# Vector-engine ordering at the block turnover: reading the expert sums, restaging x_pair, and the second layer norm

A Trainium2 kernel in raw Bass, reviewed for correctness before it was run.

## The reference

~~~python
import math
import jax, jax.numpy as jnp
from jax import lax
import numpy as np
D_MODEL = 1024
BATCH = 1
SEQ = 1024
DEPTH = 1
ATTN_HEADS = 8
ATTN_KV_HEADS = 2
ATTN_HEAD_DIM = 64
WINDOW = 128
ATTN_BLOCK = 128
ROPE_THETA = 10000.0
DN_HEADS = 4
DN_HEAD_DIM = 128
DN_CONV = 4
DN_CHUNK = 64
ATTN_Q = ATTN_HEADS * ATTN_HEAD_DIM
ATTN_KV = ATTN_KV_HEADS * ATTN_HEAD_DIM
DN_DIM = DN_HEADS * DN_HEAD_DIM
MIX_WIDTH = ATTN_Q + DN_DIM
SPLITS = (ATTN_Q, ATTN_KV, ATTN_KV, DN_DIM, DN_DIM, DN_DIM, DN_HEADS, DN_HEADS, DN_DIM)
IN_WIDTH = ATTN_Q + 2 * ATTN_KV + 4 * DN_DIM + 2 * DN_HEADS
PEER_HEADS = 8
PEER_N_KEYS = 128
PEER_N_EXPERTS = PEER_N_KEYS * PEER_N_KEYS
PEER_QUERY_DIM = 256
PEER_TOPK = 16
PEER_TOKEN_BLOCK = 128
DEEPNORM_ALPHA = (2.0 * DEPTH) ** 0.25
DEEPNORM_BETA = (8.0 * DEPTH) ** -0.25
LN_EPS = 1e-5
RMS_EPS = 1e-6
L2_EPS = 1e-6
NEG_INF = -1e30
kernel_name = 'hymba_swa_sink_gdn_peer_deepnorm'
def layer_norm(x, g, b):
    xf = x.astype(jnp.float32)
    mu = jnp.mean(xf, axis=-1, keepdims=True)
    var = jnp.mean(jnp.square(xf - mu), axis=-1, keepdims=True)
    return ((xf - mu) * lax.rsqrt(var + LN_EPS) * g.astype(jnp.float32) + b.astype(jnp.float32)).astype(x.dtype)
def rope(x, positions):
    half = x.shape[-1] // 2
    inv_freq = ROPE_THETA ** (-jnp.arange(half, dtype=jnp.float32) / half)
    ang = positions.astype(jnp.float32)[..., None] * inv_freq
    cos = jnp.cos(ang)[:, :, None, :]
    sin = jnp.sin(ang)[:, :, None, :]
    xf = x.astype(jnp.float32)
    x1, x2 = xf[..., :half], xf[..., half:]
    return jnp.concatenate([x1 * cos - x2 * sin, x2 * cos + x1 * sin], axis=-1).astype(x.dtype)
def sliding_window_sink_attention(q, k, v, sinks):
    B, T, _, hd = q.shape
    L = ATTN_BLOCK
    nb = T // L
    G = ATTN_HEADS // ATTN_KV_HEADS
    qb = q.reshape(B, nb, L, ATTN_KV_HEADS, G, hd)
    def with_prev(a):
        ab = a.reshape(B, nb, L, ATTN_KV_HEADS, hd)
        prev = jnp.pad(ab[:, :-1], ((0, 0), (1, 0), (0, 0), (0, 0), (0, 0)))
        return jnp.concatenate([prev, ab], axis=2)
    kb, vb = with_prev(k), with_prev(v)
    s = jnp.einsum('bnqhgd,bnkhd->bnhgqk', qb, kb, preferred_element_type=jnp.float32) * (hd ** -0.5)
    blk = jnp.arange(nb)[:, None] * L
    qpos = blk + jnp.arange(L)[None, :]
    kpos = blk - L + jnp.arange(2 * L)[None, :]
    delta = qpos[:, :, None] - kpos[:, None, :]
    allowed = (delta >= 0) & (delta < WINDOW) & (kpos[:, None, :] >= 0)
    s = jnp.where(allowed[None, :, None, None], s, NEG_INF)
    sink_col = jnp.broadcast_to(
        sinks.astype(jnp.float32).reshape(1, 1, ATTN_KV_HEADS, G, 1, 1), s.shape[:-1] + (1,))
    p = jax.nn.softmax(jnp.concatenate([s, sink_col], axis=-1), axis=-1)[..., :-1]
    o = jnp.einsum('bnhgqk,bnkhd->bnqhgd', p.astype(v.dtype), vb)
    return o.reshape(B, T, ATTN_HEADS * hd)
def causal_short_conv(x, w):
    K, C = w.shape
    y = lax.conv_general_dilated(
        x, w[:, None, :].astype(x.dtype), window_strides=(1,), padding=[(K - 1, 0)],
        dimension_numbers=('NWC', 'WIO', 'NWC'), feature_group_count=C)
    return jax.nn.silu(y)
def gated_delta_rule(q, k, v, g, beta):
    B, H, T, dk = q.shape
    dv = v.shape[-1]
    C = DN_CHUNK
    N = T // C
    q = q * (dk ** -0.5)
    q, k, v = (a.reshape(B, H, N, C, a.shape[-1]) for a in (q, k, v))
    g, beta = (a.reshape(B, H, N, C) for a in (g, beta))
    gc = jnp.cumsum(g, axis=-1)
    causal = jnp.tril(jnp.ones((C, C), dtype=bool))
    strict = jnp.tril(jnp.ones((C, C), dtype=bool), -1)
    diff = gc[..., :, None] - gc[..., None, :]
    decay = jnp.where(causal, jnp.exp(jnp.where(causal, diff, 0.0)), 0.0)
    k_beta = k * beta[..., None]
    a_mat = jnp.where(strict, jnp.einsum('bhnid,bhnjd->bhnij', k_beta, k) * decay, 0.0)
    eye = jnp.eye(C, dtype=q.dtype)
    rhs = jnp.concatenate([v * beta[..., None], k_beta * jnp.exp(gc)[..., None]], axis=-1)
    sol = lax.linalg.triangular_solve(eye + a_mat, rhs, left_side=True, lower=True, unit_diagonal=True)
    u, w = sol[..., :dv], sol[..., dv:]
    qk = jnp.einsum('bhnid,bhnjd->bhnij', q, k) * decay
    q_dec = q * jnp.exp(gc)[..., None]
    k_dec = k * jnp.exp(gc[..., -1:] - gc)[..., None]
    g_last = jnp.exp(gc[..., -1])
    def step(S, xs):
        qk_i, qd_i, kd_i, u_i, w_i, gl_i = xs
        v_new = u_i - jnp.einsum('bhid,bhde->bhie', w_i, S)
        o_i = jnp.einsum('bhid,bhde->bhie', qd_i, S) + jnp.einsum('bhij,bhje->bhie', qk_i, v_new)
        S = S * gl_i[..., None, None] + jnp.einsum('bhid,bhie->bhde', kd_i, v_new)
        return S, o_i
    xs = tuple(jnp.moveaxis(a, 2, 0) for a in (qk, q_dec, k_dec, u, w, g_last))
    S0 = jnp.zeros((B, H, dk, dv), q.dtype)
    _, o = lax.scan(step, S0, xs)
    return jnp.moveaxis(o, 0, 2).reshape(B, H, T, dv)
def l2_normalize(a):
    return a * lax.rsqrt(jnp.sum(jnp.square(a), axis=-1, keepdims=True) + L2_EPS)
def hybrid_mixer(x, positions, w_in, attn_sinks, conv_w, a_log, dt_bias, dn_norm_g, w_out):
    B, T, _ = x.shape
    proj = x @ w_in
    offsets = np.cumsum(SPLITS)[:-1].tolist()
    q_a, k_a, v_a, q_d, k_d, v_d, b_d, a_d, z_d = jnp.split(proj, offsets, axis=-1)
    q_a = rope(q_a.reshape(B, T, ATTN_HEADS, ATTN_HEAD_DIM), positions)
    k_a = rope(k_a.reshape(B, T, ATTN_KV_HEADS, ATTN_HEAD_DIM), positions)
    v_a = v_a.reshape(B, T, ATTN_KV_HEADS, ATTN_HEAD_DIM)
    o_attn = sliding_window_sink_attention(q_a, k_a, v_a, attn_sinks)
    qkv = causal_short_conv(jnp.concatenate([q_d, k_d, v_d], axis=-1), conv_w).astype(jnp.float32)
    q_d, k_d, v_d = jnp.split(qkv, 3, axis=-1)
    to_heads = lambda a: jnp.transpose(a.reshape(B, T, DN_HEADS, DN_HEAD_DIM), (0, 2, 1, 3))
    q_d, k_d, v_d = l2_normalize(to_heads(q_d)), l2_normalize(to_heads(k_d)), to_heads(v_d)
    beta = jnp.transpose(jax.nn.sigmoid(b_d.astype(jnp.float32)), (0, 2, 1))
    g = -jnp.exp(a_log.astype(jnp.float32)) * jax.nn.softplus(
        a_d.astype(jnp.float32) + dt_bias.astype(jnp.float32))
    g = jnp.transpose(g, (0, 2, 1))
    o_dn = jnp.transpose(gated_delta_rule(q_d, k_d, v_d, g, beta), (0, 2, 1, 3))
    o_dn = o_dn * lax.rsqrt(jnp.mean(jnp.square(o_dn), axis=-1, keepdims=True) + RMS_EPS)
    o_dn = o_dn * dn_norm_g.astype(jnp.float32) * jax.nn.silu(
        z_d.reshape(B, T, DN_HEADS, DN_HEAD_DIM).astype(jnp.float32))
    o_dn = o_dn.reshape(B, T, DN_DIM).astype(x.dtype)
    return jnp.concatenate([o_attn, o_dn], axis=-1) @ w_out
def peer_ffn(x, w_query, sub_keys, expert_u, expert_v):
    B, T, D = x.shape
    L = PEER_TOKEN_BLOCK
    K = PEER_TOPK
    xt = x.reshape(-1, L, D)
    def one_block(xb):
        q = (xb @ w_query).reshape(L, PEER_HEADS, 2, PEER_QUERY_DIM // 2)
        s = jnp.einsum('lhpd,hpkd->lhpk', q, sub_keys, preferred_element_type=jnp.float32)
        vals, idx = lax.top_k(s, K)
        cand = (vals[..., 0, :, None] + vals[..., 1, None, :]).reshape(L, PEER_HEADS, K * K)
        cidx = (idx[..., 0, :, None] * PEER_N_KEYS + idx[..., 1, None, :]).reshape(L, PEER_HEADS, K * K)
        best, pos = lax.top_k(cand, K)
        expert = jnp.take_along_axis(cidx, pos, axis=-1)
        gate = jax.nn.softmax(best, axis=-1)
        u = expert_u[expert]
        v = expert_v[expert]
        h = jax.nn.gelu(jnp.einsum('ld,lhkd->lhk', xb, u), approximate=False)
        return jnp.einsum('lhk,lhkd->ld', (h * gate).astype(xb.dtype), v)
    return lax.map(one_block, xt).reshape(B, T, D)
def setup_inputs(seed: int = 0) -> dict:
    key = jax.random.key(seed)
    ks = jax.random.split(key, 20)
    f32 = jnp.float32
    nrm = lambda k, shape, std: jax.random.normal(k, shape, f32) * std
    x = nrm(ks[0], (BATCH, SEQ, D_MODEL), 1.0)
    positions = jnp.broadcast_to(jnp.arange(SEQ, dtype=jnp.int32)[None, :], (BATCH, SEQ))
    w_in = nrm(ks[1], (D_MODEL, IN_WIDTH), D_MODEL ** -0.5)
    attn_sinks = nrm(ks[2], (ATTN_HEADS,), 0.5)
    conv_w = nrm(ks[3], (DN_CONV, 3 * DN_DIM), DN_CONV ** -0.5)
    a_log = jnp.log(jax.random.uniform(ks[4], (DN_HEADS,), f32, 1.0, 16.0))
    dt = jnp.exp(jax.random.uniform(ks[5], (DN_HEADS,), f32, math.log(1e-3), math.log(1e-1)))
    dt_bias = dt + jnp.log(-jnp.expm1(-dt))
    dn_norm_g = 1.0 + nrm(ks[6], (DN_HEAD_DIM,), 0.02)
    w_out = nrm(ks[7], (MIX_WIDTH, D_MODEL), MIX_WIDTH ** -0.5 * DEEPNORM_BETA)
    ln1_g = 1.0 + nrm(ks[8], (D_MODEL,), 0.02)
    ln1_b = nrm(ks[9], (D_MODEL,), 0.02)
    peer_w_query = nrm(ks[10], (D_MODEL, PEER_HEADS * PEER_QUERY_DIM), D_MODEL ** -0.5)
    peer_sub_keys = nrm(ks[11], (PEER_HEADS, 2, PEER_N_KEYS, PEER_QUERY_DIM // 2), (PEER_QUERY_DIM // 2) ** -0.5)
    peer_u = nrm(ks[12], (PEER_N_EXPERTS, D_MODEL), D_MODEL ** -0.5)
    peer_v = nrm(ks[13], (PEER_N_EXPERTS, D_MODEL), DEEPNORM_BETA)
    ln2_g = 1.0 + nrm(ks[14], (D_MODEL,), 0.02)
    ln2_b = nrm(ks[15], (D_MODEL,), 0.02)
    return {'x': x, 'positions': positions, 'w_in': w_in, 'attn_sinks': attn_sinks,
            'conv_w': conv_w, 'a_log': a_log, 'dt_bias': dt_bias, 'dn_norm_g': dn_norm_g,
            'w_out': w_out, 'ln1_g': ln1_g, 'ln1_b': ln1_b, 'peer_w_query': peer_w_query,
            'peer_sub_keys': peer_sub_keys, 'peer_u': peer_u, 'peer_v': peer_v,
            'ln2_g': ln2_g, 'ln2_b': ln2_b}
def reference(x, positions, w_in, attn_sinks, conv_w, a_log, dt_bias, dn_norm_g, w_out,
              ln1_g, ln1_b, peer_w_query, peer_sub_keys, peer_u, peer_v, ln2_g, ln2_b):
    h = x
    for _ in range(DEPTH):
        mix = hybrid_mixer(h, positions, w_in, attn_sinks, conv_w, a_log, dt_bias, dn_norm_g, w_out)
        h = layer_norm(DEEPNORM_ALPHA * h + mix, ln1_g, ln1_b)
        ffn = peer_ffn(h, peer_w_query, peer_sub_keys, peer_u, peer_v)
        h = layer_norm(DEEPNORM_ALPHA * h + ffn, ln2_g, ln2_b)
    return h
_drawn_inputs = setup_inputs
def setup_inputs(seed=0):
    import zlib
    import numpy as np
    out = dict(_drawn_inputs(seed))
    spreads = {}
    factors = {'attn_sinks': 8.0, 'dn_norm_g': 3.142, 'ln2_g': 2.875, 'ln2_b': 2.865}
    for name, (base, spread) in spreads.items():
        noise = np.random.default_rng([zlib.crc32(name.encode()), seed]).standard_normal(out[name].shape)
        drawn = base * np.exp(spread * noise) if base else spread * noise
        out[name] = __import__('jax').numpy.asarray(drawn.astype(out[name].dtype))
    for name, factor in factors.items():
        out[name] = (out[name] * factor).astype(out[name].dtype)
    return out
~~~

## The kernel before

This version failed with a data race:

~~~text
RaceCondition: Single-core race (core 0)
WRITE(x_pair) without proper synchronization with prior op READ(x_pair) which is DVE instruction #814, but this WRITE is only synchronized with DVE instructions through #813.
Prior Instruction I-9836 : DVE TensorScalarPtr wait:S[added]>=R[DVE_tmp_9833] out=[dt.float32@oT_set:[[1024, 64], [1, 512]]] in=[dt.float32@x_pair_set:[[2048, 64], [1, 512]], 1.189207115002721, dt.float32@expert_sum0_set:[[512, 64], [1, 512]]] op0=AluOpType.mult reverse0=False op1=AluOpType.add reverse1=False apply_transpose=False is_tensor_scalar_addr=False is_scalar_tensor_tensor=True is_tensor_tensor_scan=False negate_second_output=False 
Current Instruction I-9844 : DVE TensorCopy out=[dt.float32@x_pair_set:[[2048, 64], [1, 1024]]] in=[dt.float32@x1_set:[[1024, 64], [1, 1024]]] 
~~~

Parts that the change does not touch are left out, as marked.

~~~python
import math
from contextlib import ExitStack
import numpy as np
import concourse.bass as bass
from concourse import mybir
from concourse.alu_op_type import AluOpType as ALU
ACT = mybir.ActivationFunctionType
AX = mybir.AxisListType
F32, I32, U32 = mybir.dt.float32, mybir.dt.int32, mybir.dt.uint32
P = 128
SEQ, D = 1024, 1024
NB = SEQ // P
KT = D // P
HEADS, KV, HD = 8, 2, 64
GROUP = HEADS // KV
HALF = HD // 2
DH, DK = 4, 128
CHUNK = 64
TAPS = 4
PH, KEYS, TOPK = 8, 128, 16
LISTS = 2 * PH
SLOTS = PH * TOPK
ALPHA = 2.0 ** 0.25
LN_EPS, RMS_EPS, L2_EPS = 1e-5, 1e-6, 1e-6
NEG = -1e30
LOWEST = -3e38
W = 256
IN_CHUNKS = (HEADS * HD + 2 * KV * HD + 4 * DH * DK) // W
OUT_CHUNKS = D // W
Q_CHUNKS = LISTS * P // W
CHUNKS = IN_CHUNKS + OUT_CHUNKS + Q_CHUNKS
RING = 8
PAIRS = SLOTS // 2
SPAN = P // 2
PART = SLOTS // 4
DIAGS = 4
KEPT = (0, 1, IN_CHUNKS, IN_CHUNKS + 1)
STREAMED = [c for c in range(CHUNKS) if c not in KEPT]
EARLY = 2 + RING * 2 * D // (KT * W)
TWO_PI = (6.28125, 2029.0 / 2 ** 20, 2 * math.pi - 6.28125 - 2029.0 / 2 ** 20)
CONSTS = {}
# ... lines 42 to 48 left out
CONST_COLS = _at
# ... lines 50 to 69 left out
EARLIER = dict(
# ... lines 71 to 75 left out
NEXT_IN = ("more1", "sel1", "rest1", "pick1", "top2", "more2", "sel2", "rest2", "pick2", "top3", "more3")
AFTER_IN = ("sel3", "rest3", "pick3")
OWN = {name: 1 for name in ("top1",) + NEXT_IN + AFTER_IN}
# ... lines 79 to 99 left out
def build(nc, io):
    ctx = ExitStack()
    with ctx:
        def sb(name, cols, dt=F32, parts=P):
            return ctx.enter_context(nc.sbuf_tensor(name, [parts, cols], dt))
        def sem(name):
            return ctx.enter_context(nc.semaphore(name))
        def signal(name, per_block=1, before=0):
            return Signal(sem(name), per_block, before)
        bank = [ctx.enter_context(nc.psum_tensor(f"bank{i}", [P, 512], F32)) for i in range(6)]
        expert_sum = [ctx.enter_context(nc.psum_tensor(f"expert_sum{i}", [P, 512], F32)) for i in range(2)]
        const = sb("const", CONST_COLS)
        C = {k: const[:, a:b] for k, (a, b) in CONSTS.items()}
# ... lines 113 to 125 left out
        LN_ROWS = slice(HD, HD + 8)
# ... lines 127 to 156 left out
        S_BETA, S_EB, S_AX, S_NX, S_MN, S_SP, S_G, S_GC, S_GL, S_EGC, S_BG, S_KD = (4 * i for i in range(12))
        S_MAX, S_NMAX, S_SUM, S_SNK, S_DEN, S_RIN = (48 + 8 * i for i in range(6))
        S_SS, S_VE, S_LN, S_R, S_T = (96 + 4 * i for i in range(5))
        S_LN1, S_OUT = 120, 200
        S_GM, S_GS, S_GR = 160, 168, 176
        S_RT = 184
# ... lines 163 to 257 left out
        added = signal("added", SLOTS, before=RING)
        sums_read = signal("sums_read", 1, before=1)
        out_ready = signal("out_ready", 1, before=1)
        staged = signal("staged", 4)
        stored = signal("stored", 16, before=32)
        DVE_STEPS, ACT_STEPS, LN_STEPS = 94, 6, 7
# ... lines 264 to 274 left out
        A_ROT, A_T = 16, 10
        A_QT = 8
        A_P, A_PT = 0, 4
        A_ATT = 2
        att = arena[:, A_ATT * 512:(A_ATT + 2) * 512]
        A_SQ = 12
# ... lines 281 to 283 left out
        A_Z, A_TT, A_U, A_WT, A_VN = A_N2, A_N2T, A_N4, A_N4T, A_N8
        A_N, A_O = A_UG, A_DD
        A_QP, A_S, A_CAND, A_HOT, A_BEST = 0, 4, 8, 12, 14
# ... lines 287 to 364 left out
        def _(pe):
# ... lines 366 to 618 left out
            def experts(n, last):
                for q in range(taken[0], last):
                    if q == 0:
                        pe.wait_ge(*sums_read.at(n, 0))
                    for j in (2 * q, 2 * q + 1):
                        pe.wait_ge(*gathered[j % RING].at(n, arrived(j)))
# ... lines 625 to 867 left out
        def _(dve):
# ... lines 869 to 883 left out
            dve.memset(conv_in[:, :], 0.0).then_inc(conv_tail.sem, 1)
            for unused in (rows_staged, sums_read, out_ready):
                dve.sem_inc(unused.sem, unused.before)
            dve.wait_ge(setup_in, setup)
# ... lines 888 to 986 left out
                tt(rot[:, :, 0:HALF], rtmp[0], rtmp[1], ALU.subtract).then_inc(roped.sem, 1)
                tt(rot[:, :, HALF:HD], rtmp[2], rtmp[3], ALU.add).then_inc(roped.sem, 1)
                dve.wait_ge(*att_kept.at(n, 0))
                dve.tensor_copy(vrows[:, 1, :], att[:, 640:768])
                mark("rope")
                dve.wait_ge(*gate_exp.at(n, 1))
                then(n, ts(col(S_EB, DH), col(S_EB, DH), 1.0, None, ALU.add))
                then(n, dve.reciprocal(col(S_BETA, DH), col(S_EB, DH)))
                then(n, ts(col(S_AX, DH), col(S_AX, DH), 0.0, None, ALU.max))
                then(n, tt(col(S_SP, DH), col(S_SP, DH), col(S_AX, DH), ALU.add))
                tt(col(S_G, DH), col(S_SP, DH), neg_a[:, :], ALU.mult).then_inc(g_ready.sem, 1)
                mark("gates")
                conv_taps(n, 1)
                mark("taps1")
                for i in range(4):
                    dve.wait_ge(*scored.at(n, i + 1))
                    stt(out=by_head(tile(A_P + i), 2), in0=by_head(bank[2 + i][:, :], 2), scalar=HD ** -0.5,
                        in1=over_heads(mask[:, :], 2), op0=ALU.mult, op1=ALU.add).then_inc(masked.sem, 1)
                dve.wait_ge(*masked.at(n, 4))
                then(n, dve.tensor_reduce(col(S_MAX, HEADS), arena[:, A_P * 512:(A_P + 4) * 512].rearrange("p (h c) -> p h c", h=HEADS),
                                          AX.X, ALU.max))
                then(n, tt(col(S_MAX, HEADS), col(S_MAX, HEADS), sinks[:, :], ALU.max))
                tt(col(S_SNK, HEADS), sinks[:, :], col(S_MAX, HEADS), ALU.subtract)
                ts(col(S_NMAX, HEADS), col(S_MAX, HEADS), -1.0, None, ALU.mult).then_inc(neg_max.sem, 1)
                ts(mask[:, 0:P], mask[:, P:2 * P], -1.0, NEG, ALU.mult, ALU.add)
                mark("scores")
                conv_taps(n, 2)
                mark("taps2")
                conv_taps(n, 3)
                dve.tensor_copy(conv3[:, :, 0:TAPS - 1], conv3[:, :, P:P + TAPS - 1]).then_inc(conv_tail.sem, 1)
                mark("softmax")
                dve.wait_ge(*probs.at(n, 9))
                then(n, tt(col(S_DEN, HEADS), col(S_SUM, HEADS), col(S_SNK, HEADS), ALU.add))
                then(n, dve.reciprocal(col(S_RIN, HEADS), col(S_DEN, HEADS)))
                mark("turn_p")
                dve.wait_ge(*probs_T.at(n, 4))
                dve.wait_ge(*g_ready.at(n, 1))
                tt(by_head(tile(A_UG)), over_heads(C["upto"], DH), over_cols(col(S_G, DH), P), ALU.mult).then_inc(g_ready.sem, 1)
                dve.wait_ge(*att_o.at(n, 1))
                tt(o_cat[:, 0:512].rearrange("p (h c) -> p h c", h=HEADS), bank[4][:, :].rearrange("p (h c) -> p h c", h=HEADS),
                   over_cols(col(S_RIN, HEADS), HD), ALU.mult).then_inc(att_out.sem, 1)
                mark("att_o")
                mark("norms")
                dve.wait_ge(*gc_copied.at(n, 2))
                then(n, tt(by_head(tile(A_DD)), by_head(bank[0][:, :]), over_cols(col(S_GC, DH), P), ALU.subtract))
                ts(tile(A_DI), tile(A_DD), 0.0, None, ALU.max).then_inc(diffs.sem, 1)
                ts(tile(A_DT), tile(A_DD), 0.0, None, ALU.min).then_inc(diffs.sem, 1)
                tt(col(S_BG, DH), col(S_BETA, DH), col(S_EGC, DH), ALU.mult)
                tt(col(S_KD, DH), col(S_GL, DH), col(S_GC, DH), ALU.subtract).then_inc(kd_pre.sem, 1)
                dve.wait_ge(*inv_norms.at(n, 1))
                tt(conv[:, 0:1024], conv[:, 0:1024], tile(A_SQ, 2), ALU.mult).then_inc(qk_normed.sem, 1)
                mark("decay")
                dve.wait_ge(*decays.at(n, 1))
                then(n, tt(by_head(tile(A_DI)), by_head(tile(A_DI)), over_heads(C["strict"], DH), ALU.mult))
                then(n, tt(by_head(tile(A_DI)), by_head(tile(A_DI)), over_cols(col(S_BETA, DH), P), ALU.mult))
                dve.wait_ge(*ktok.at(n, 2))
                tt(tile(A_A), bank[5][:, :], tile(A_DI), ALU.mult).then_inc(a_ready.sem, 1)
                dve.wait_ge(*a_ready.at(n, 1))
                tt(by_head(tile(A_N)), by_head(tile(A_A)), over_heads(C["same16"], DH), ALU.mult)
                dve.wait_ge(*kd_exp.at(n, 1))
                dve.wait_ge(*ktok.at(n, 1))
                tt(by_head(tile(A_KBG)), by_head(bank[3][:, :]), over_cols(col(S_BG, DH), P), ALU.mult).then_inc(scaled.sem, 1)
                tt(by_head(tile(A_KDEC)), by_head(bank[3][:, :]), over_cols(col(S_KD, DH), P), ALU.mult).then_inc(scaled.sem, 1)
                mark("kk")
                dve.wait_ge(*aT.at(n, 1))
                tt(by_head(tile(A_NT)), by_head(bank[0][:, :]), over_heads(C["same16"], DH), ALU.mult).then_inc(nT_ready.sem, 1)
                dve.wait_ge(*nT_ready.at(n, 1))
                stt(out=by_head(tile(A_R)), in0=by_head(tile(A_NT)), scalar=-1.0, in1=over_heads(C["ident"], DH),
                    op0=ALU.mult, op1=ALU.add).then_inc(x0_ready.sem, 1)
                dve.wait_ge(*ktok.at(n, 3))
                tt(by_head(tile(A_VB)), by_head(bank[4][:, :]), over_cols(col(S_BETA, DH), P), ALU.mult).then_inc(scaled.sem, 1)
                mark("aT")
                tt(by_head(tile(A_E32)), by_head(tile(A_A)), over_heads(C["off32"], DH), ALU.mult)
                tt(by_head(tile(A_E64)), by_head(tile(A_A)), over_heads(C["off64"], DH), ALU.mult)
                dve.wait_ge(*decays.at(n, 2))
                then(n, tt(by_head(tile(A_DT)), by_head(tile(A_DT)), over_heads(C["upto"], DH), ALU.mult))
                mark("pow2")
                dve.wait_ge(*prod.at(n, 1))
                tt(tile(A_R), tile(A_R), bank[0][:, :], ALU.add).then_inc(prod_added.sem, 1)
                dve.wait_ge(*ktok.at(n, 4))
                tt(tile(A_QKT), bank[2][:, :], tile(A_DT), ALU.mult).then_inc(scaled.sem, 1)
                tt(tile(A_QDT), conv[:, 0:512], tile(A_EG), ALU.mult).then_inc(scaled.sem, 1)
                mark("pow4")
                for k, b, name in ((1, 3, "pow8"), (2, 4, "prod3")):
                    dve.wait_ge(*prod.at(n, k + 1))
                    dve.wait_ge(*prod_added.at(n, k))
                    tt(tile(A_R), tile(A_R), bank[b][:, :], ALU.add).then_inc(prod_added.sem, 1)
                    mark(name)
                for m, b in enumerate((1, 5)):
                    mark(("turn32", "turn64")[m])
                    dve.wait_ge(*merge.at(n, m + 1))
                    tt(tile(A_R), tile(A_R), bank[b][:, :], ALU.subtract).then_inc(merged.sem, 1)
                    mark(("merge32", "merge64")[m])
                mark("solve")
                bw, bk = 3, 4
                for c in range(2):
                    rows = slice(c * CHUNK, (c + 1) * CHUNK)
                    dve.wait_ge(*solved_copied.at(n, 1))
                    dve.wait_ge(*w_state.at(n, c + 1))
                    tt(tile(A_VN)[rows, :], tile(A_U)[rows, :], bank[bw][rows, :], ALU.subtract).then_inc(v_new.sem, 1)
                    mark(("ws0", "ws1")[c])
                    dve.wait_ge(*kv_done.at(n, c + 1))
                    dve.wait_ge(*o_done.at(n, c + 1))
                    last = (c + 1) * CHUNK - 1
                    for h in range(DH):
                        hs = slice(h * P, (h + 1) * P)
                        ins = stt(out=state[:, hs], in0=state[:, hs], scalar=tile(A_EG)[:, h * P + last:h * P + last + 1],
                                  in1=bank[bk][:, hs], op0=ALU.mult, op1=ALU.add)
                    ins.then_inc(state_new.sem, 1)
                    mark(("kv0", "kv1")[c])
                dve.wait_ge(*o_copied.at(n, 2))
                then(n, tt(tile(A_DI), tile(A_O), tile(A_O), ALU.mult))
                then(n, dve.tensor_reduce(col(S_SS, DH), by_head(tile(A_DI)), AX.X, ALU.add))
                ts(col(S_SS, DH), col(S_SS, DH), 1.0 / DK, None, ALU.mult).then_inc(o_ms.sem, 1)
                then(n, tt(by_head(tile(A_O)), by_head(tile(A_O)), over_heads(norm_g[:, :], DH), ALU.mult))
                dve.wait_ge(*silu_done.at(n, 1))
                then(n, tt(tile(A_O), tile(A_O), z[:, :], ALU.mult))
                dve.wait_ge(*root.at(n, 1))
                refine(lambda ins: then(n, ins), col(S_RT, DH), col(S_SS, DH), RMS_EPS, col(S_RT + 4, DH))
                tt(by_head(o_cat[:, 512:1024]), by_head(tile(A_O)), over_cols(col(S_RT, DH), P), ALU.mult).then_inc(dn_out.sem, 1)
                mark("dn")
                mark("o_T")
                mark("out0")
                mark("out1")
                dve.wait_ge(*x_loaded.at(n, 16))
                for i in range(2):
                    dve.wait_ge(*chunk_used.at(n, IN_CHUNKS + 2 * (i + 1)))
                    ins = stt(out=x1[:, i * 512:(i + 1) * 512], in0=x1[:, i * 512:(i + 1) * 512], scalar=ALPHA,
                              in1=bank[3 + i][:, :], op0=ALU.mult, op1=ALU.add)
                    if i == 0:
                        mark("out2")
                ins.then_inc(residual.sem, 1)
                dve.wait_ge(*residual.at(n, 1))
                norm_stats(lambda ins: then(n, ins), x1, S_LN1, var_ready)
                mark("out3")
                norm_scale(lambda ins: then(n, ins), x1, LN1_G, ln1_rows.at(n, 1), S_LN1, root.at(n, 2))
                mark("scale1")
                norm_shift(x1, LN1_B, ln1_rows.at(n, 2)).then_inc(x1_ready.sem, 1)
                mark("shift1")
                mark("x1_T")
                mark("half_q")
                mark("qu0")
                for i in range(4):
                    dve.wait_ge(*key_scores_c.at(n, i + 1))
                    then(n, sixteen_best(n, best_v, best_i, [arena[:, A_S * 512 + l * KEYS:A_S * 512 + (l + 1) * KEYS] for l in range(4 * i, 4 * i + 4)], 4 * i,
                                         lambda: mark(f"top{i}")))
                    keys_of = slice(4 * i * TOPK, 4 * (i + 1) * TOPK)
                    dve.tensor_copy(best_if[:, keys_of], best_i[:, keys_of])
                    mark(f"more{i}")
                    pair = (2 * i, 2 * i + 1)
                    cands = [arena[:, A_CAND * 512 + h * 256:A_CAND * 512 + (h + 1) * 256] for h in pair]
                    for h, cd in zip(pair, cands):
                        ins = tt(cd.rearrange("p (a b) -> p a b", a=TOPK), bv[:, h, 0, :].unsqueeze(2).to_broadcast([P, TOPK, TOPK]),
                                 bv[:, h, 1, :].unsqueeze(1).to_broadcast([P, TOPK, TOPK]), ALU.add)
                    then(n, ins)
                    then(n, sixteen_best(n, top_v, top_p, cands, 2 * i, lambda: mark(f"sel{i}")))
                    if i in (0, 3):
                        hs = slice(0, 2) if i == 0 else slice(2, PH)
                        tt(gt[:, hs], tv[:, hs], tv[:, hs, 0:1].to_broadcast([P, hs.stop - hs.start, TOPK]), ALU.subtract).then_inc(best_sub.sem, 1)
                    mark(f"rest{i}")
                    two = slice(2 * i * TOPK, 2 * (i + 1) * TOPK)
                    ts(pos_u[:, two], top_p[:, two], 4, None, ALU.logical_shift_right)
                    then(n, ts(pos_v[:, two], top_p[:, two], TOPK - 1, None, ALU.bitwise_and))
                    dve.tensor_copy(pos_hi[:, two], pos_u[:, two])
                    then(n, dve.tensor_copy(pos_lo[:, two], pos_v[:, two]))
                    sides = [(side, h) for side in range(2) for h in pair]
                    for side, h in sides:
                        ph = (pos_hi, pos_lo)[side][:, h * TOPK:(h + 1) * TOPK]
                        ins = tt(hot[:, 2 * side + h % 2], over_heads(C["iota"], TOPK), over_cols(ph, TOPK), ALU.is_equal)
                    then(n, ins)
                    for side, h in sides:
                        ins = tt(hot[:, 2 * side + h % 2], hot[:, 2 * side + h % 2], bi[:, h, side, :].unsqueeze(1).to_broadcast([P, TOPK, TOPK]), ALU.mult)
                    then(n, ins)
                    for side, pos_s in enumerate((pos_hi, pos_lo)):
                        ins = dve.tensor_reduce(pos_s[:, two], hot[:, 2 * side:2 * side + 2].rearrange("p h k i -> p (h k) i"), AX.X, ALU.add)
                    then(n, ins)
                    ins = stt(out=pos_hi[:, two], in0=pos_hi[:, two], scalar=float(KEYS), in1=pos_lo[:, two], op0=ALU.mult, op1=ALU.add)
                    then(n, ins)
                    by_pair(expert_used, pos_hi, i * PART, (i + 1) * PART).then_inc(staged.sem, 1)
                    mark(f"pick{i}")
                    if i == 0:
                        weights_out(n, 1, slice(0, 2))
                        turn_over(n)
                weights_out(n, 2, slice(2, PH))
                by_pair(gate_used, gate, PART, SLOTS).then_inc(late_gates.sem, 1)
            def weights_out(n, part, hs):
                dve.wait_ge(*best_exp.at(n, part))
                then(n, dve.tensor_reduce(col(S_GS + hs.start, hs.stop - hs.start), gt[:, hs], AX.X, ALU.add))
                then(n, dve.reciprocal(col(S_GR + hs.start, hs.stop - hs.start), col(S_GS + hs.start, hs.stop - hs.start)))
                tt(gt[:, hs], gt[:, hs], over_cols(col(S_GR + hs.start, hs.stop - hs.start), TOPK), ALU.mult).then_inc(gates_out.sem, 1)
                dve.wait_ge(*gates_out.at(n, part))
            def by_pair(dst, src, first, last):
                to = dst[:, first:last].rearrange("p (m c) -> p m c", c=2)
                of = src[:, first:last].rearrange("p (m s) -> p m s", s=2)
                for s in range(2):
                    for c in range(2):
                        ins = dve.tensor_copy(to[s * SPAN:(s + 1) * SPAN, :, c], of[c * SPAN:(c + 1) * SPAN, :, s])
                return ins
            def stage_rows(n):
                by_pair(gate_used, gate, 0, PART)
                for s in range(2):
                    for c in range(2):
                        ins = dve.tensor_copy(x_pair[s * SPAN:(s + 1) * SPAN, c * D:(c + 1) * D], x1[c * SPAN:(c + 1) * SPAN, :])
                ins.then_inc(rows_staged.sem, 1)
            def experts(n, first, last):
                if first == 0:
                    dve.wait_ge(*rows_staged.at(n, 1))
                for q in range(first, last):
                    for j in (2 * q, 2 * q + 1):
                        dve.wait_ge(*gathered[j % RING].at(n, arrived(j)))
                        u = ring3[:, j % RING, 0:D]
                        dve.tensor_tensor_reduce(u, u, x_pair[:, (j % 2) * D:(j % 2 + 1) * D], 1.0, 0.0, ALU.mult, ALU.add, h_raw[:, j:j + 1]).then_inc(dotted.sem, 1)
            out_steps = [0]
            def then_out(n):
                def wait_for(ins):
                    out_steps[0] += 1
                    ins.then_inc(dve_out_done.sem, 1)
                    dve.wait_ge(*dve_out_done.at(n, out_steps[0]))
                return wait_for
            def read_sums(n):
                dve.wait_ge(*added.at(n, SLOTS))
                for i in range(2):
                    for c in range(2):
                        rows = slice(c * SPAN, (c + 1) * SPAN)
                        ins = stt(out=oT[rows, i * 512:(i + 1) * 512], in0=x_pair[rows, c * D + i * 512:c * D + (i + 1) * 512],
                                  scalar=ALPHA, in1=expert_sum[i][rows, :], op0=ALU.mult, op1=ALU.add)
                ins.then_inc(sums_read.sem, 1)
            def second_stats(n):
                out_steps[0] = 0
                dve.wait_ge(*sums_read.at(n, 1))
                norm_stats(then_out(n), oT, S_OUT, var_out)
            def second_scale(n):
                norm_scale(then_out(n), oT, LN2_G, ln2_rows.at(n, 1), S_OUT, root_out.at(n, 1))
                assert out_steps[0] == LN_STEPS, out_steps
            def second_shift(n):
                norm_shift(oT, LN2_B, ln2_rows.at(n, 2)).then_inc(out_ready.sem, 1)
            def turn_over(n):
                dve.wait_ge(*chunk_used.at(n, CHUNKS))
                read_sums(n - 1)
                stage_rows(n)
            def marks(n):
                return Marks(lambda a, b: experts(n - 1, a, b), lambda a, b: experts(n, a, b),
                             {"top1": lambda: second_stats(n - 1), "more1": lambda: second_scale(n - 1),
                              "sel1": lambda: second_shift(n - 1)})
            mix(0, Marks(own=lambda a, b: experts(0, a, b)), stage_rows)
            assert steps[0] == DVE_STEPS, steps
            with dve.Fori(1, NB - 1) as n:
                mix(n, marks(n), turn_over)
            mix(NB - 1, marks(NB - 1), turn_over)
            experts(NB - 1, sum(OWN.values()), PAIRS)
            read_sums(NB - 1)
            second_stats(NB - 1)
            second_scale(NB - 1)
            second_shift(NB - 1)
def chunked(w):
    d, m = w.shape
    return np.ascontiguousarray(w.reshape(d // P, P, m // W, W).transpose(2, 1, 0, 3)).reshape(m // W, P, -1)
def by_partition(a):
    return np.ascontiguousarray(a.reshape(-1, P, a.shape[1]).transpose(1, 0, 2)).reshape(P, -1)
def kernel(**inputs):
    import concourse.bacc as bacc
    from concourse.bass_utils import run_bass_kernel_spmd
    a = {k: np.asarray(v) for k, v in inputs.items()}
    x = a["x"].reshape(SEQ, D)
    w_in = a["w_in"]
    qkv, dn = HEADS * HD + 2 * KV * HD, DH * DK
    b_at = qkv + 3 * dn
    z_at = b_at + 2 * DH
    w_main = np.concatenate([w_in[:, :b_at], w_in[:, z_at:]], axis=1)
    arrays = {
        "consts": constants(),
        "weights": np.concatenate([chunked(w_main), chunked(a["w_out"]), chunked(a["peer_w_query"])], axis=0),
        "w_ba": by_partition(w_in[:, b_at:z_at]),
        "sub_keys": np.ascontiguousarray(a["peer_sub_keys"].transpose(3, 0, 1, 2)).reshape(P, -1),
        "conv_w": np.ascontiguousarray(a["conv_w"].reshape(TAPS, 3 * DH, P).transpose(2, 1, 0)).reshape(P, -1),
        "xT": np.ascontiguousarray(x.reshape(NB, P, KT, P).transpose(0, 3, 2, 1)).reshape(NB, P, D),
        "x": x.reshape(NB, P, D),
        "positions": np.ascontiguousarray(a["positions"].reshape(NB, P).T.astype(np.int32)),
        "ln_rows": np.stack([a[k] for k in ("ln1_g", "ln1_b", "ln2_g", "ln2_b")]).reshape(8, D // 2),
        "uv": np.concatenate([a["peer_u"], a["peer_v"]], axis=1),
    }
    for k in ("a_log", "dt_bias", "dn_norm_g", "attn_sinks"):
        arrays[k] = a[k]
    nc = bacc.Bacc("TRN2", target_bir_lowering=False, num_devices=1)
    io = {k: nc.dram_tensor(f"in_{k}", v.shape, mybir.dt.from_np(v.dtype), kind="ExternalInput").ap() for k, v in arrays.items()}
    io["out"] = nc.dram_tensor("out_0", (NB, P, D), F32, kind="ExternalOutput").ap()
    build(nc, io)
    r = run_bass_kernel_spmd(nc, [{f"in_{k}": v for k, v in arrays.items()}], core_ids=[0])
    return r.results[0]["out_0"].reshape(1, SEQ, D)
~~~

## The change

At each block boundary the Vector engine adds the finished expert sums to the scaled residual in `x_pair`, then refills `x_pair` with the new block's rows. The change places the wait on `sums_read` in `stage_rows`, just before the refill, so the reads of the old rows are complete before they are replaced. The same wait then also serves the second layer norm, whose own wait is dropped inside the pipeline. An explicit wait is kept for the last block, which has no following turnover.

~~~diff
--- before.py
+++ after.py
@@ -1183,8 +1183,9 @@
                         ins = dve.tensor_copy(to[s * SPAN:(s + 1) * SPAN, :, c], of[c * SPAN:(c + 1) * SPAN, :, s])
                 return ins
             def stage_rows(n):
                 by_pair(gate_used, gate, 0, PART)
+                dve.wait_ge(*sums_read.at(n, 0))
                 for s in range(2):
                     for c in range(2):
                         ins = dve.tensor_copy(x_pair[s * SPAN:(s + 1) * SPAN, c * D:(c + 1) * D], x1[c * SPAN:(c + 1) * SPAN, :])
                 ins.then_inc(rows_staged.sem, 1)
@@ -1212,9 +1213,8 @@
                                   scalar=ALPHA, in1=expert_sum[i][rows, :], op0=ALU.mult, op1=ALU.add)
                 ins.then_inc(sums_read.sem, 1)
             def second_stats(n):
                 out_steps[0] = 0
-                dve.wait_ge(*sums_read.at(n, 1))
                 norm_stats(then_out(n), oT, S_OUT, var_out)
             def second_scale(n):
                 norm_scale(then_out(n), oT, LN2_G, ln2_rows.at(n, 1), S_OUT, root_out.at(n, 1))
                 assert out_steps[0] == LN_STEPS, out_steps
@@ -1234,8 +1234,9 @@
                 mix(n, marks(n), turn_over)
             mix(NB - 1, marks(NB - 1), turn_over)
             experts(NB - 1, sum(OWN.values()), PAIRS)
             read_sums(NB - 1)
+            dve.wait_ge(*sums_read.at(NB - 1, 1))
             second_stats(NB - 1)
             second_scale(NB - 1)
             second_shift(NB - 1)
 def chunked(w):
~~~

## The check

The check is the build for the chip, then a run in the instruction-level simulator with its race detector on. The run must end, and the outputs must be finite and agree with the reference within bounds. The ways it can end:

A. it passes
B. a data race: two accesses to the same memory (SBUF, PSUM or DRAM) that nothing orders, a PSUM bank conflict among them
C. a semaphore race: a wait that different increments can meet, or an increment or clear that is not ordered with a wait and can change what the wait sees
D. deadlock or hang: instructions wait on each other for ever, whether the build finds the cycle, the simulator stops, or the run times out
E. NaN or inf turns up in an output or on the way
F. wrong values: finite, but they differ from the reference by more than the check allows
G. a read of memory that was never written or still holds another tile's data, or an access out of bounds
H. the build refuses the kernel: no space, an operand or instruction that the hardware rules do not allow, or a check of the builder such as low-precision accumulation
I. the chip stops the program with an error

## The review, before the run

**The reported race, x_pair.** `read_sums(n - 1)` reads `x_pair` in four `stt` calls, and `stage_rows(n)` then overwrites it, all on the Vector engine. The Trainium skill (VectorE: DVE Perf Modes) says the drain between Vector operations is not a data-visibility fence, and the detector likewise requires a semaphore here.

The new line is `dve.wait_ge(*sums_read.at(n, 0))`. The increment sits on the last of the four `stt` instructions (`ins.then_inc(sums_read.sem, 1)`). The detector tracks a position in Vector order ("through #813"), so this wait covers all four reads. It also comes before the first of the four copies into `x_pair`.

**Counts.** `sums_read` has one increment per block and `before=1`, and `dve.sem_inc(unused.sem, unused.before)` supplies that first 1. `Signal` is not shown. The PE's use of `sums_read.at(n, 0)` at q == 0 implies `at(n, k)` = 1 + n + k.
- Block 0: `stage_rows(0)` waits for 1, already met by the `sem_inc`. There is no deadlock.
- Block n: `read_sums(n-1)` raises the semaphore to n + 1, and the wait asks for n + 1.
- Tail: `read_sums(7)` raises it to 9, and `sums_read.at(NB - 1, 1)` asks for 9.

All increments come from the Vector engine in order, so no wait can be met by a different increment. The PE still waits on `sums_read.at(n, 0)` before it reuses `expert_sum`.

**The removed wait.** `second_stats(n-1)` used to wait for `sums_read.at(n-1, 1)`, which is also n + 1. It is called at mark "top1", inside the i = 1 trip. `turn_over(n)` runs at the end of the i = 0 trip, so the same threshold has already been passed. `oT` is therefore complete before `norm_stats` reads it. The tail has no `stage_rows`, and its wait was added explicitly.

**gate_used.** `by_pair(gate_used, gate, 0, PART)` still runs before the new wait. It does not touch `x_pair` or `oT`. Its readers in the earlier block should be finished by `added.at(n-1, SLOTS)`, on which `read_sums` waits. These copies also preceded the reported write in the failing run without a complaint.

**Other users of x_pair.** The dot products of block n-1 read it on the Vector engine. The PE's `added` count can only complete after they finish, so the wait on `added` orders them. The dot products of block n wait on `rows_staged.at(n, 1)`. `read_sums` takes rows c and columns c*D, which is where `stage_rows` puts x1's own half, so the values are right.

**oT.** `read_sums` writes it after `chunk_used.at(n, CHUNKS)`, so PE reads of the earlier contents are done. Later steps use `dve_out_done`, and the store is released by `out_ready`. Reuse in the next block depends on `stored`, whose waits are in hidden code.

**x1.** Block 1 loaded x into `x1` after `stage_rows(0)` in the failing run without a report. That handshake is unchanged.

**Build.** The loop loses one register-valued wait and gains one. The change uses neither `then` nor `then_out`, so the `DVE_STEPS` and `LN_STEPS` assertions are unaffected. Shapes, dtypes and arithmetic are unchanged.

**Least trusted place.** The earlier failure carried a register-valued wait on `added`, so it was inside the `Fori`, most likely on its first trip at block 1's turnover. `second_stats`, `second_scale`, `second_shift`, the output store and the reuse of `oT` in block 2 may therefore never have run under the detector in this form. The PE side of `ln2_rows`, the ACT side of `root_out` and the waits on `stored` are not shown. A second race or a stall there is the main remaining risk. Nothing visible points to one.

Chances: A 0.74, B 0.13, C 0.02, D 0.04, E 0.01, F 0.03, G 0.01, H 0.01, I 0.01.

Forecast: A

## The result

The version failed with a data race.

~~~text
RaceCondition: Single-core race (core 0)
WRITE(oT) without proper synchronization with prior op READ(oT) that updates stored to 144, but this WRITE only waited on stored >= 128. The prior op is SDMA packets on HWDGE queue of Activation (qActDynamicHW) engines 0,1,2,3,4,5,6,7,8,9,10,11,12,13,14,15 (#14 on engine 0).
Prior Instruction I-7708 : ACT DMACopy wait:S[out_ready]>=8 out=[dt.float32@out_0_set+786432:[[1024, 128], [1, 1024]]] in=[dt.float32@oT_set:[[1024, 128], [1, 1024]]] queue=qActDynamicHW mode=Copy oob_is_err=True cce_op=AluOpType.bypass single_packet=False ant_dge_precooked=True  update:S[stored]+=16
Current Instruction I-11362 : DVE TensorScalarPtr wait:S[added]>=1032 out=[dt.float32@oT_set:[[1024, 64], [1, 512]]] in=[dt.float32@x_pair_set:[[2048, 64], [1, 512]], 1.189207115002721, dt.float32@expert_sum0_set:[[512, 64], [1, 512]]] op0=AluOpType.mult reverse0=False op1=AluOpType.add reverse1=False apply_transpose=False is_tensor_scalar_addr=False is_scalar_tensor_tensor=True is_tensor_tensor_scan=False negate_second_output=False 
~~~

## The repair

A later version passed the same check. Against the failing version:

~~~diff
--- before.py
+++ after.py
@@ -1228,18 +1228,19 @@
                 return Marks(lambda a, b: experts(n - 1, a, b), lambda a, b: experts(n, a, b),
                              {"top1": lambda: second_stats(n - 1), "more1": lambda: second_scale(n - 1),
                               "sel1": lambda: second_shift(n - 1)})
             mix(0, Marks(own=lambda a, b: experts(0, a, b)), stage_rows)
             assert steps[0] == DVE_STEPS, steps
             with dve.Fori(1, NB - 1) as n:
                 mix(n, marks(n), turn_over)
             mix(NB - 1, marks(NB - 1), turn_over)
             experts(NB - 1, sum(OWN.values()), PAIRS)
+            dve.wait_ge(*stored.at(NB - 1, 0))
             read_sums(NB - 1)
             dve.wait_ge(*sums_read.at(NB - 1, 1))
             second_stats(NB - 1)
             second_scale(NB - 1)
             second_shift(NB - 1)
 def chunked(w):
     d, m = w.shape
     return np.ascontiguousarray(w.reshape(d // P, P, m // W, W).transpose(2, 1, 0, 3)).reshape(m // W, P, -1)
 def by_partition(a):
~~~

## Why

**The fault.** `oT` is a single buffer. `read_sums` writes it, the second layer norm rewrites it in place, and a DMA on the Activation queue copies it to the output. The last call, `read_sums(NB - 1)` in the tail, overwrites `oT` with nothing to say that the previous block's store has finished reading it.

**The tool's numbers.** They fix the formula `at(n, k)` = before + per_block·n + k.
- The prior instruction writes `out_0_set+786432`. One block is 128 × 1024 = 131072 elements, so this is block 6.
- It waits on `out_ready` >= 8, which is 1 + 6 + 1, or `out_ready.at(6, 1)`.
- It raises `stored` to 32 + 16·6 + 16 = 144.
- The current write waits on `added` >= 1032, which is 8 + 128·7 + 128, or `added.at(7, SLOTS)`. That is `read_sums(7)`, the tail call. Its output and inputs carry no offset, so it is the first of the four `stt` calls (i = 0, c = 0).
- The Vector engine had waited only for `stored` >= 128, which is 32 + 16·6. That says block 5's store is done.

**Order of events.** In `mix(7)`, `turn_over(7)` runs `read_sums(6)`. This needs block 5's store to be finished, and 128 is exactly that threshold. The second norm of block 6 then runs at marks "top1", "more1" and "sel1". `second_shift(6)` raises `out_ready` to 8, which lets the Activation queue start block 6's store.

After "sel1", the waits shown are on scores, gates, gathered rows and their like, and none is on `stored`. The tail then runs `experts(NB - 1, ...)` and `read_sums(NB - 1)`, whose one wait is `dve.wait_ge(*added.at(n, SLOTS))`. The count `added` speaks for the PE's sums and says nothing about the store.

Earlier blocks drew no report, so each turnover must come after whatever gives the next `stored` threshold. The tail has no following `mix`, so that step is missing.

**The change under review.** It did not create this. The `read_sums(NB - 1)` line in the tail, with no wait on `stored` before it in the tail, stood there before. The earlier run stopped at an `x_pair` write after a register-valued wait, inside the `Fori`, and so never reached the tail. The new `dve.wait_ge(*sums_read.at(n, 0))` did its work, since this run reached the tail with no `x_pair` report. The `sums_read` lines have nothing to do with `oT` against its store.

**The repair.** One line is added: `dve.wait_ge(*stored.at(NB - 1, 0))`, which is `stored` >= 32 + 16·7 = 144. It stands before the first write of `read_sums(7)`.

It is a real cure. Block 7's store waits for `out_ready` to be raised by `second_shift(NB - 1)`, which comes later on the Vector engine. No increments of that store can make up the 144, so reaching it means all sixteen shares of block 6's store have landed.

Nor did it stall. The wait that the tool shows on that store is `out_ready` >= 8, which the Vector engine raised earlier in `mix(7)`. The rest of the Activation engine's program is not shown, but the repaired version passed.

**Not settled.** The place where the Vector engine obtains `stored` >= 128, directly or through another engine, is not shown. That the version before would have raced here too, once past `x_pair`, follows from the code but was not run.

## On a chip

The hazard is real on a chip: the Trainium skill (DMA: Bandwidth & Descriptors) makes the full completion increment the only sign that a DMA's data has landed, and a late store would send block 7's values out as part of block 6. With `OWN` as printed, 15 of the 64 pairs are done inside `mix`, so 98 dot products of 1024 elements run on the Vector engine between the store's release and the overwrite at the least; the store has therefore probably finished by luck of timing. No chip run is shown.

## The review in hindsight

The review went wrong at the `oT` item, though not at its first sentence, "`read_sums` writes it after `chunk_used.at(n, CHUNKS)`". That holds for the tail too, because `read_sums(NB - 1)` comes after `turn_over(NB - 1)` in Vector order. But it speaks for the PE's reads and says nothing about the store.

The faulty step is "Reuse in the next block depends on `stored`, whose waits are in hidden code", which assumed that the hidden waits cover every reuse. For the turnovers this could not be checked. For the tail the Vector engine's own waits could be; those of the other engines are not shown.

Block 6's store is released by `second_shift` at "sel1" of `mix(7)`. Going from there through the rest of `mix`, `experts` and `read_sums(NB - 1)`, the shown Vector code has waits on `added`, `gathered` and others, and none on `stored`. A wait placed before "sel1" cannot cover a store that is released at "sel1".

The review did treat the tail apart for `sums_read`, noting that it "has no `stage_rows`", but did not put the same question to `oT`. It rightly held the `x_pair` repair to be sound, and it named the output store and `oT` reuse among the least trusted places. It placed that doubt in block 2 and not at the last block.

## What to carry to other kernels

When the last trip of a pipelined loop is peeled into a tail, list for each reused buffer the waits that the loop's turnover gives it, and check that the tail makes each of them again or that an earlier wait still covers it there. For a buffer that a DMA is reading, compute the completion count needed before the overwrite, find a wait for that number after the DMA's release, and check that no other DMA in flight can supply part of the count. After a first race report is cured, review the code that the stopped run never reached as if it were new.
